# A change to a kernel

A Trainium2 kernel in raw Bass for eight cores. Each change is traced through the code before it is run; then its result is given, and at the end why.

## The inputs

From the reference program:

~~~python
D_MODEL = 1024
BATCH = 4
SEQ = 4096
DEPTH = 1
GRID_W = 64
HEAD_DIM = 64
N_NA_HEADS = D_MODEL // 128
NA_WIDTH = N_NA_HEADS * HEAD_DIM
WIN_H = 8
WIN_W = 16
N_FOURIER_GROUPS = 4
FOURIER_WIDTH = D_MODEL // 2
FOURIER_GROUP_DIM = FOURIER_WIDTH // N_FOURIER_GROUPS
IN_WIDTH = 3 * NA_WIDTH + FOURIER_WIDTH + 2 * D_MODEL
D_FF = 4 * D_MODEL
N_MOD = 6
EPS = 1e-6
def setup_inputs(seed: int = 0) -> dict:
    key = jax.random.key(seed)
    ks = jax.random.split(key, 18)
    f32 = jnp.float32
    def nrm(k, shape, fan_in):
        return jax.random.normal(k, shape, f32) * (fan_in ** -0.5)
    L = DEPTH
    return {
        "x": jax.random.normal(ks[0], (BATCH, SEQ, D_MODEL), f32),
        "c": jax.random.normal(ks[1], (BATCH, D_MODEL), f32),
        "norm1_w": 1.0 + 0.05 * jax.random.normal(ks[2], (L, D_MODEL), f32),
        "norm2_w": 1.0 + 0.05 * jax.random.normal(ks[3], (L, D_MODEL), f32),
        "w_ada": nrm(ks[4], (L, D_MODEL, N_MOD * D_MODEL), D_MODEL) * 0.5,
        "b_ada": 0.02 * jax.random.normal(ks[5], (L, N_MOD * D_MODEL), f32),
        "w_in": nrm(ks[6], (L, D_MODEL, IN_WIDTH), D_MODEL),
        "b_in": 0.02 * jax.random.normal(ks[7], (L, IN_WIDTH), f32),
        "q_norm_w": 1.0 + 0.05 * jax.random.normal(ks[8], (L, HEAD_DIM), f32),
        "k_norm_w": 1.0 + 0.05 * jax.random.normal(ks[9], (L, HEAD_DIM), f32),
        "rpb": 0.1 * jax.random.normal(ks[10], (L, N_NA_HEADS, 2 * WIN_H - 1, 2 * WIN_W - 1), f32),
        "w_na_out": nrm(ks[11], (L, NA_WIDTH, D_MODEL), NA_WIDTH),
        "w_fn_out": nrm(ks[12], (L, FOURIER_WIDTH, D_MODEL), FOURIER_WIDTH),
        "b_fn_out": 0.02 * jax.random.normal(ks[13], (L, D_MODEL), f32),
        "w_o": nrm(ks[14], (L, D_MODEL, D_MODEL), D_MODEL),
        "w_mlp_in": nrm(ks[15], (L, D_MODEL, D_FF), D_MODEL),
        "w_mlp_out": nrm(ks[16], (L, D_FF, D_MODEL), D_FF),
    }
~~~

## The kernel

This version passes the check below. Parts that the changes do not touch are left out, as marked.

~~~python
import contextlib
import numpy as np
import ml_dtypes
import concourse.bass as bass
import concourse.mybir as mybir
from concourse.bass_utils import run_bass_kernel_spmd
F32 = mybir.dt.float32
BF16 = mybir.dt.bfloat16
AF = mybir.ActivationFunctionType
ALU = mybir.AluOpType
AX = mybir.AxisListType
EPS = 1e-6
KB = 1024
# ... lines 14 to 20 stand in the diff
    qkv = [(kind, idx) for idx in range(4) for kind in "qkv"]
    fold = [x for i in range(8) for x in (qkv[i], ("w", i))] + [("b", 0)] + qkv[8:]
    last = ["q0", "k0", "v0", "q1", "k1", "v1", "q2", "k2", "m0", "q3", "k3", "v2", "K0", "K1", "V0", "K2", "K3", "m1",
            "V1", "v3"]
    groups = [["q0", "q1", "q2", "k0", "q3", "k1", "v0", "k2", "v1", "k3", "v2", "v3"],
              [kind + str(idx) for kind, idx in fold], [kind + str(idx) for kind, idx in qkv], last]
    order = [(g, name) for g, names in enumerate(groups) for name in names]
# ... lines 28 to 31 left out
    for g, pairs in enumerate([((0, 2), (4, 3)), ((0, 4), (9, 5)), ((0, 6), (4, 7)), ((0, 8), (7, 9), (13, 10))]):
        for at, q in pairs:
            i = base[g] + at
            put(i, "S", 2 * q)
            put(i + 1, "S", 2 * q + 1)
# ... lines 37 to 45 left out
    for p in range(len(order) + LAG):
        steps += inject.get(p, [])
        if p < len(order):
# ... lines 49 to 51 left out
            steps.append(("P", p, kind, idx, o, j if kind in "qk" else -1, o not in seen))
# ... lines 53 to 59 left out
def filler():
# ... lines 61 to 63 left out
    for M in range(8):
        b = 2 + 11 * M
        if M < 6:
            fill[b + 1].append(("S", 22 + 2 * M))
            fill[b + 4].append(("S", 23 + 2 * M))
            fill[b + 6].append(("L", 11 + M))
            fill[b + 7].append(("D", 11 + M))
        for t, h, at in ((0, 0, 1), (0, 1, 3), (1, 0, 7), (1, 1, 9)):
            fill[b + at].append(("V", M, t, h, 0))
            fill[b + at + 1].append(("V", M, t, h, 1))
        for t, e, at in ((0, 0, 6), (0, 1, 7), (1, 0, 11), (1, 1, 12)):
# ... lines 75 to 85 left out
def build_program():
    nc = bass.Bass("TRN2", target_bir_lowering=False)
    def din(name, shape, dt=F32):
        return nc.dram_tensor(name, list(shape), dt, kind="ExternalInput").ap()
# ... lines 90 to 96 left out
    btab_d = din("btab", [128, 8 * BT_HEAD])
# ... lines 98 to 119 left out
    PROJ = [s for s in STEPS if s[0] == "P"]
# ... lines 121 to 129 left out
    ITEMS = [(lp, h) for lp in range(16) for h in range(8)]
    FILL = filler()
    STEPS16 = [(qt, tb) for qt in range(4) for tb in range(4)]
    BEG, END, EVA, EVD = {}, {}, {}, {}
    def use_ends(key, by_act):
        END[key] = len(END) + 1
        if by_act:
            EVA[key] = len(EVA) + 1
        else:
            EVD[key] = len(EVD) + 1
    for it in range(129):
        for f in FILL[it]:
            if f[0] == "V":
                if f[4] == 0:
                    BEG[f[:4]] = len(BEG)
                else:
                    use_ends(f[:4], True)
            elif f[0] in "TXmZ":
                BEG[f] = len(BEG)
                use_ends(f, f[0] == "X" and f[3] == 1)
        if it < 128 and it % 8 == 3 and it >= 8 or it == 127:
            BEG[("att", it // 8 - 1 if it < 127 else 15)] = len(BEG)
            use_ends(("att", it // 8 - 1 if it < 127 else 15), False)
    AT = {n: key for key, n in BEG.items()}
    es = contextlib.ExitStack()
    with es:
        arena = es.enter_context(nc.sbuf_tensor("arena", [128, ARENA_BYTES // 2], BF16))
        PS_all = es.enter_context(nc.psum_tensor("ps_all", [128, 4096], F32))
        def sem(name):
            return es.enter_context(nc.semaphore(name))
        def V(off, shape, dt):
            n = int(np.prod(shape[1:]))
            esz = 2 if dt == BF16 else 4
            off = int(off)
            assert off % 4 == 0 and off + n * esz <= ARENA_BYTES, (off, shape)
            v = arena[0:shape[0], off // 2:(off + n * esz) // 2]
            if dt == F32:
                v = v.bitcast(F32)
            if len(shape) == 3:
                v = v.rearrange("p (a b) -> p a b", a=shape[1])
            elif len(shape) == 4:
                v = v.rearrange("p (a b c) -> p a b c", a=shape[1], b=shape[2])
            return v
        def bank(k):
            return PS_all[:, k * 512:(k + 1) * 512]
        def pair(k):
            return PS_all[:, k * 1024:(k + 1) * 1024]
        def bank_bf(k):
            return bank(k).bitcast(BF16)
        def bc(ap, shape):
            return ap.to_broadcast(list(shape))
# ... lines 181 to 198 left out
        brow = V(3 * KB, [128, 512], BF16)
        gate1_bc = V(4 * KB, [128, 1024], F32)
        gate2_bc = V(8 * KB, [128, 1024], F32)
        screp = V(12 * KB, [128, 8, 128], BF16)
        wada_buf = [V((14 + i * 8) * KB, [128, 8, 512], BF16) for i in range(4)]
        hT_own = V(14 * KB, [128, 8, 2048], BF16)
        qT = V(46 * KB, [128, 4, 2048], BF16)
# ... lines 206 to 212 stand in the diff
        wuT = V(171 * KB, [128, 4, 1024], BF16)
        wada2 = V(171 * KB, [128, 8, 512], BF16)
        xin = [V((179 + i * 4) * KB, [128, 1024], F32) for i in range(3)]
        junk = V(191 * KB, [128, 1024], BF16)
        kf = [V(o * KB, [128, 512], F32) for o in (193, 195)]
# ... lines 218 to 229 stand in the diff
        XC_OFF = [155 * KB, 155 * KB + 2560, 155 * KB + 5120, 187 * KB, 187 * KB + 2560]
        Xc = [V(o, [128, 2, 512], BF16) for o in XC_OFF]
        Tc = [V(o + 2048, [128, 2, 128], BF16) for o in XC_OFF]
        twb = V(205 * KB, [128, 128], BF16)
        YT = V(80 * KB, [128, 4, 2048], BF16)
        Zv = YT.rearrange("p g (b c l) -> p c (g b) l", b=4, c=64)
        WgA = [V(o * KB, [128, 8, 256], BF16) for o in (171, 175, 163, 167)]
        WgB = [V(o * KB, [128, 8, 256], BF16) for o in (143, 139, 131, 135)]
        Wna = V(147 * KB, [128, 4, 1024], BF16)
        Wfn = V(179 * KB, [128, 4, 1024], BF16)
        stga = [V(o * KB, [128, 512], F32) for o in (187, 191)]
        stgb = [V(o * KB, [128, 512], F32) for o in (189, 84)]
        mT = V(96 * KB, [128, 8, 2048], BF16)
        sa = [V((62 + i * 2) * KB, [128, 512], F32) for i in range(2)]
        sbg = [V((66 + i * 2) * KB, [128, 512], F32) for i in range(2)]
        t1 = [V((70 + i * 2) * KB, [128, 512], F32) for i in range(2)]
# ... lines 246 to 253 stand in the diff
        h2T = V(14 * KB, [128, 8, 2048], BF16)
# ... lines 255 to 261 stand in the diff
        s_win = {k: sem(f"w{k}_in") for k in "qrkvw"}
        s_ss, s_lnx = sem("x_ss"), sem("x_ln")
        s_x, s_rst, s_xs = [sem(f"x_in{i}") for i in range(3)], sem("x_rstd"), sem("xs_ready")
        s_tp, s_tpe = sem("tp_done"), sem("hT_ready")
# ... lines 266 to 272 stand in the diff
        s_wna, s_wg, s_wf, s_wfn = sem("wna_in"), [sem(f"wg_in{i}") for i in range(4)], [sem("wf_in0"), sem("wf_in1")], sem("wfn_ready")
        s_mg, s_sa, s_sb, s_t1, s_t2, s_m = sem("mg_mm"), sem("sig_a"), sem("sig_b"), sem("mg_t1"), sem("mg_t2"), sem("mT_ready")
        s_so, s_wo = [sem("wo_in0"), sem("wo_in1")], sem("wo_ready")
        s_xr, s_C, s_acc = [sem(f"xr_in{i}") for i in range(4)], sem("wo_mm"), sem("acc_x1")
        s_xs2, s_tp2, s_h2 = sem("xs2_ready"), sem("tp2_done"), sem("h2T_ready")
        s_w1 = [sem("w1_in0"), sem("w1_in1")]
        s_st2, s_w2 = [sem("w2_in0"), sem("w2_in1")], sem("w2_ready")
# ... lines 280 to 293 stand in the diff
            def mod2(out, i):
                if i in (0, 1, 6, 7):
                    for kc in range(8):
                        ins = e.matmul(out, lhsT=screp[:, kc, :], rhs=wada2[:, kc, :], start=(kc == 0), stop=(kc == 7))
                else:
                    for cb in range(4):
# ... lines 300 to 320 left out
            for nb in range(4):
                e.wait_ge(s_wa[nb], 16)
                for cb in range(4):
                    for kc in range(8):
                        ins = e.matmul(bank(7)[:, nb * 4 + cb:nb * 4 + cb + 1],
# ... lines 326 to 328 left out
            for s in STEPS:
# ... lines 330 to 332 left out
                elif s[0] == "P":
# ... lines 334 to 336 left out
                    if p >= 6:
                        old = PROJ[p - 6]
                        if old[5] >= 0:
                            e.wait_ge(s_qk, old[5] + 1)
# ... lines 341 to 346 left out
                    out = bank(1 + p % 6)
# ... lines 348 to 368 left out
                    ins.then_inc(s_pj)
                elif s[0] == "Q":
                    j = s[1]
                    n = 512 if QK[j][4] < 4 else 256
                    e.wait_ge(s_sq, j + 1)
                    if j >= 1:
# ... lines 375 to 391 stand in the diff
                e.wait_ge(s_fin, 2 * lp + 2)
                spare_free(e, key)
                tpa = spare(key).bitcast(BF16)
                attf = att[lp % 2].rearrange("p a b -> p (a b)")
                for hp in range(4):
                    ins = e.transpose(out=tpa[:, hp * 128:(hp + 1) * 128], in_=attf[:, hp * 128:(hp + 1) * 128],
                                      identity=ident)
                ins.then_inc(s_mu)
            def fill(f):
# ... lines 401 to 411 left out
                elif f[0] == "V":
                    _, M, t, h, part = f
                    key = f[:4]
                    if part == 0:
                        if h == 1 and t == 0:
                            e.wait_ge(s_mD, EVD[("T", M, 1)])
                        spare_free(e, key)
                    for kc in range(4 * part, 4 * part + 4):
                        lhsT = hTs[M % 2][:, kc, t * 128:(t + 1) * 128] if h == 1 else hT_own[:, kc, 2 * M + t::16]
                        ins = e.matmul(spare(key), lhsT=lhsT, rhs=Wup[:, kc, :], start=(kc == 0), stop=(kc == 7))
# ... lines 422 to 433 left out
                elif f[0] == "Z":
                    k1 = f[1]
                    c, sl = k1 % 32 // 2, k1 % 2
                    rows = slice(64 if k1 == 32 else 0, 64 if k1 == 0 else 128)
# ... lines 438 to 442 left out
                    for g in range(4):
                        gs = slice(g * 128, (g + 1) * 128)
# ... lines 445 to 447 left out
                        if k1 == 0:
                            ins = e.matmul(zo, lhsT=brow[64:65, gs], rhs=twb[64:65, :], start=False, stop=True)
                    ins.then_inc(s_mu)
            e.wait_ge(s_qk, NQ)
            e.wait_ge(s_kw, NK)
            e.wait_ge(s_pe_ev, len(EVP))
# ... lines 454 to 468 stand in the diff
                    att_tp(lp - 1)
# ... lines 470 to 476 stand in the diff
            for it in range(32):
                oc, tb = it // 4, it % 4
                kb = 4 * (it % 2)
                cols = slice(tb * 512, (tb + 1) * 512)
                oA = slice(oc * 128, (oc + 1) * 128)
                oG = slice((oc % 2) * 128, (oc % 2 + 1) * 128)
                if it % 8 == 0:
                    e.wait_ge(s_wg[it // 8], 32)
                if it >= 2:
                    e.wait_ge(s_t2, it - 1)
                for kc in range(8):
                    e.matmul(bank(kb), lhsT=WgA[oc // 2][:, kc, oG], rhs=hT_own[:, kc, cols], start=(kc == 0), stop=(kc == 7))
                for kc in range(8):
                    e.matmul(bank(kb + 1), lhsT=WgB[oc // 2][:, kc, oG], rhs=hT_own[:, kc, cols], start=(kc == 0),
                             stop=(kc == 7))
                for hp in range(4):
                    e.matmul(bank(kb + 2), lhsT=Wna[:, hp, oA], rhs=attT[:, hp, cols], start=(hp == 0),
                             stop=(hp == 3))
                for gq in range(4):
                    ins = e.matmul(bank(kb + 3), lhsT=Wfn[:, gq, oA], rhs=YT[:, gq, cols], start=(gq == 0),
                                   stop=(gq == 3))
                ins.then_inc(s_mg)
            def tp2(q):
                e.wait_ge(s_xs2, 2 * q + 2)
                for half in range(2):
                    b = 2 * q + half
                    if b >= 2:
                        e.wait_ge(s_h2, b - 1)
                    for k in range(4):
                        for t in range(2):
                            kc = 4 * half + k
# ... lines 508 to 517 stand in the diff
                    hc = slice(half * 512, (half + 1) * 512)
                    for oc in range(8):
# ... lines 520 to 536 stand in the diff
                    ins.then_inc(s_u)
            def down(i):
                qt, tb = STEPS16[i]
                if tb == 0:
                    e.wait_ge(s_w2, 8 * (qt + 1))
                e.wait_ge(s_a, 8 * (i + 1))
                for tl in range(4):
                    for half in range(2):
                        n = 8 * i + 2 * tl + half
                        if n >= 4:
                            e.wait_ge(s_ac2, n - 3)
                        hc = slice(half * 512, (half + 1) * 512)
                        for fc in range(8):
# ... lines 550 to 561 stand in the diff
            def square(n):
                e.wait_ge(s_x[n % 3], 16 * (n // 3 + 1))
                e.activation(out=junk, in_=xin[n % 3], func=AF.Square, accum_out=stat[:, n:n + 1]).then_inc(s_ss)
            def rnorm(q):
                st = stat[:, 2 * q:2 * q + 2]
                e.wait_ge(s_ss, 2 * q + 2)
                e.activation(out=st, in_=st, func=AF.Ln, scale=1.0, bias=eps1k).then_inc(s_lnx)
                e.wait_ge(s_lnx, q + 1)
                e.activation(out=st, in_=st, func=AF.Exp, scale=-0.5).then_inc(s_rst)
# ... lines 571 to 579 left out
            for s in STEPS:
                if s[0] == "S":
# ... lines 582 to 585 left out
                elif s[0] == "P" and s[5] >= 0:
# ... lines 587 to 592 left out
                    e.activation(out=sq[j % 3][:, 0:n], in_=bank(1 + p % 6)[:, 0:n], func=AF.Square,
                                 bias=bin_pp[:, bcol:bcol + 1], scale=1.0).then_inc(s_sq)
                elif s[0] == "Q":
                    j = s[1]
                    n = 512 if QK[j][4] < 4 else 256
                    rs = rstd[j % 2][:, 0:n]
                    e.wait_ge(s_bn, j + 1)
                    if j >= 2:
                        e.wait_ge(s_qk, j - 1)
                    e.activation(out=rs, in_=bank(7)[:, 0:n], func=AF.Ln, scale=1.0, bias=eps64).then_inc(s_ln)
                    e.wait_ge(s_ln, j + 1)
                    e.activation(out=rs, in_=rs, func=AF.Exp, scale=-0.5).then_inc(s_rs)
# ... lines 605 to 617 stand in the diff
                    square(f[1])
                elif f[0] == "L":
                    rnorm(f[1])
                elif f[0] == "V" and f[4] == 1:
                    _, M, t, h, _ = f
                    e.wait_ge(s_mu, END[f[:4]])
                    if M >= 1:
# ... lines 625 to 632 left out
                elif f[0] == "Z":
                    k1 = f[1]
                    w = 1 if k1 in (0, 32) else 2
                    zin = spare(f).rearrange("p (b s g l) -> p b s g l", b=2, s=2, l=8)
                    e.wait_ge(s_mu, END[f])
                    if k1 == 0:
                        e.wait_ge(s_PV, 96)
# ... lines 640 to 649 stand in the diff
                fill(f)
            for it in range(32):
                oc, kb, st = it // 4, 4 * (it % 2), it % 2
                e.wait_ge(s_mg, it + 1)
                if it >= 2:
                    e.wait_ge(s_t2, it - 1)
                e.activation(out=sa[st], in_=bank(kb), func=AF.Sigmoid, bias=bin_pp[:, 16 + oc:17 + oc],
                             scale=1.0).then_inc(s_sa)
                e.activation(out=sbg[st], in_=bank(kb + 1), func=AF.Sigmoid, bias=bin_pp[:, 24 + oc:25 + oc],
                             scale=1.0).then_inc(s_sb)
            e.wait_ge(s_wo, 8)
            for g in range(16):
                st = stat[:, 40 + g:41 + g]
                e.wait_ge(s_acc, g + 1)
                e.activation(out=junk2, in_=acc[g], func=AF.Square, accum_out=st).then_inc(s_ak)
# ... lines 665 to 669 left out
                e.activation(out=st, in_=st, func=AF.Exp, scale=-0.5).then_inc(s_ak)
# ... lines 671 to 674 left out
                e.activation(out=xs2[g % 4], in_=acc[g], func=AF.Copy, scale=st).then_inc(s_xs2)
            for n in range(128):
# ... lines 677 to 679 left out
                e.activation(out=sqf[n % 2], in_=bank(n % 4), func=AF.Square).then_inc(s_sqf)
        def dve_program(e):
# ... lines 682 to 686 left out
            e.scalar_tensor_tensor(out=kw8, in0=qkw[:, 1:2], scalar=8.0, in1=qkw[:, 0:1], op0=ALU.mult, op1=ALU.mult)
            e.tensor_scalar(out=n1w32, in0=n1w, scalar1=32.0, scalar2=None, op0=ALU.mult)
            e.tensor_scalar(out=n2w32, in0=n2w, scalar1=32.0, scalar2=None, op0=ALU.mult)
# ... lines 690 to 694 left out
            def scale_x(q):
# ... lines 696 to 700 left out
                for n in (2 * q, 2 * q + 1):
                    e.tensor_scalar(out=xs[n % 4], in0=xin[n % 3], scalar1=stat[:, n:n + 1], scalar2=None,
                                    op0=ALU.mult).then_inc(s_xs)
# ... lines 704 to 706 left out
            e.tensor_tensor(out=ppx[:, 0:16], in0=bank(7)[:, 0:16], in1=bada_pp[:, 0:16], op=ALU.add).then_inc(s_vk)
            own += 1
            e.wait_ge(s_vk, own)
            e.scalar_tensor_tensor(out=gs1, in0=ppx[:, 8:16], scalar=1.0, in1=n1w32, op0=ALU.add,
                                   op1=ALU.mult).then_inc(s_m1)
# ... lines 712 to 723 left out
            for s in STEPS:
                if s[0] == "D":
                    scale_x(s[1])
                elif s[0] == "B":
# ... lines 728 to 731 left out
                    for k in range(4):
                        kc = 4 * half + k
                        tp = bank_bf(b if b < 4 else 0)
                        ins = e.tensor_scalar(out=dst[:, kc, :], in0=tp[:, k * 256:(k + 1) * 256],
                                              scalar1=gs1[:, kc:kc + 1], scalar2=sh1[:, kc:kc + 1], op0=ALU.mult,
                                              op1=ALU.add)
                    ins.then_inc(s_tpe)
                elif s[0] == "P":
# ... lines 740 to 744 left out
                    if kind == "v":
                        e.tensor_copy(out=Vaug[:, 4 * o + idx, :, 0:64],
                                      in_=bank(k).rearrange("p (a b) -> p a b", a=8)).then_inc(s_pe_ev)
                    elif kind == "w":
                        e.tensor_copy(out=Wup[:, idx, :], in_=bank(k)).then_inc(s_pe_ev)
                    elif kind == "b":
                        e.tensor_copy(out=brow[64:65, :], in_=bank(k)[64:65, :]).then_inc(s_pe_ev)
                    else:
                        mod2(bank(k), idx, s_pe_ev)
                elif s[0] == "Q":
# ... lines 755 to 758 left out
                    e.wait_ge(s_rs, j + 1)
                    if kind == "q":
                        dst = qT[:, idx, o * 512:o * 512 + n]
                    else:
                        i = KJ.index(j)
                        dst = kf[i % 2][:, 0:n]
                        if i >= 2:
# ... lines 766 to 781 stand in the diff
                e.wait_ge(s_PV, 8 * lp + 4 * half + 4)
                if lp >= 2:
                    e.wait_ge(s_fin, 2 * lp - 2)
                e.reciprocal(out=rec[lp % 2][:, hs], in_=Ops[half][:, :, 64]).then_inc(s_rec)
            def att_norm(lp, half):
                hs = slice(half * 4, half * 4 + 4)
# ... lines 788 to 790 left out
                e.tensor_tensor(out=att[lp % 2][:, hs, :], in0=Ops[half][:, :, 0:64],
                                in1=bc(rec[lp % 2][:, hs].unsqueeze(2), [128, 4, 64]), op=ALU.mult).then_inc(s_fin)
            def att_out(lp):
                key = ("att", lp)
                e.wait_ge(s_mu, END[key])
                e.tensor_tensor(out=attT[:, :, lp * 128:(lp + 1) * 128],
                                in0=spare(key).bitcast(BF16)[:, 0:512].rearrange("p (a b) -> p a b", a=4),
                                in1=bc(bin_pp[:, 8:12].unsqueeze(2), [128, 4, 128]), op=ALU.add).then_inc(s_mD)
            def fill(f):
                if f[0] == "T":
# ... lines 801 to 808 left out
                    for k in range(4):
                        kc = 4 * half + k
                        ins = e.tensor_scalar(out=hTs[M % 2][:, kc, :], in0=tp[:, k * 256:(k + 1) * 256],
                                              scalar1=gs1[:, kc:kc + 1], scalar2=sh1[:, kc:kc + 1], op0=ALU.mult,
# ... lines 813 to 829 left out
                    e.wait_ge(s_zB, ZORD.index(k1) + 1)
                    e.tensor_copy(out=zcols(k1)[0:65], in_=zin[0:65, 0, 0:w]).then_inc(s_mD)
                elif f[0] == "F":
                    r = f[1]
                    e.wait_ge(s_wf[r % 2], 32 * (r // 2 + 1))
                    e.scalar_tensor_tensor(out=Wfn[:, r // 2, (r % 2) * 512:(r % 2 + 1) * 512], in0=stgb[r % 2], scalar=svec,
# ... lines 836 to 849 stand in the diff
                    att_norm(lp - 1, 1)
                for f in FILL[it]:
                    fill(f)
                if h == 3 and lp > 0:
                    att_out(lp - 1)
            att_rec(15, 1)
# ... lines 856 to 860 left out
            e.scalar_tensor_tensor(out=gs2, in0=ppx[:, 24:32], scalar=1.0, in1=n2w32, op0=ALU.add,
                                   op1=ALU.mult).then_inc(s_m2)
            for it in range(32):
                oc, kb, st = it // 4, 4 * (it % 2), it % 2
                e.wait_ge(s_sa, it + 1)
                if it >= 2:
                    e.wait_ge(s_m, it - 1)
                e.tensor_tensor(out=t1[st], in0=bank(kb + 2), in1=sa[st], op=ALU.mult).then_inc(s_t1)
                e.wait_ge(s_sb, it + 1)
                e.scalar_tensor_tensor(out=t2[st].rearrange("p (l c) -> p l c", l=8),
                                       in0=bank(kb + 3).rearrange("p (c l) -> p l c", l=8),
                                       scalar=bfn_pp[:, oc:oc + 1], in1=sbg[st].rearrange("p (l c) -> p l c", l=8),
                                       op0=ALU.add, op1=ALU.mult).then_inc(s_t2)
            e.wait_ge(s_m2, 1)
            def h2(q):
                for half in range(2):
                    b = 2 * q + half
                    e.wait_ge(s_tp2, b + 1)
                    for k in range(4):
                        kc = 4 * half + k
                        ins = e.tensor_scalar(out=h2T[:, kc, q * 256:(q + 1) * 256],
                                              in0=bank_bf(4 + half)[:, k * 256:(k + 1) * 256],
                                              scalar1=gs2[:, kc:kc + 1], scalar2=sh2[:, kc:kc + 1], op0=ALU.mult,
                                              op1=ALU.add)
                    ins.then_inc(s_h2)
            for g in range(16):
                e.wait_ge(s_C, g + 1)
                e.wait_ge(s_xr[g % 4], 16 * (g // 4 + 1))
# ... lines 889 to 895 stand in the diff
                for fc in range(8):
                    n = 8 * i + fc
                    e.wait_ge(s_sqf, n + 1)
# ... lines 899 to 904 stand in the diff
                qt, tb = STEPS16[i]
                for tl in range(4):
                    for half in range(2):
                        n, g = 8 * i + 2 * tl + half, 4 * tb + tl
                        hc = slice(half * 512, (half + 1) * 512)
                        e.wait_ge(s_d, n + 1)
                        if qt >= 1 and tl == 0 and half == 0:
                            e.wait_ge(s_ac2, 8 * (i - 4) + 8)
                        e.tensor_tensor(out=acc[g][:, hc], in0=bank(4 + n % 4), in1=acc[g][:, hc], op=ALU.add).then_inc(s_ac2)
        def pool_program(e):
# ... lines 915 to 919 left out
            for i, kind in ((1, "k"), (2, "v")):
                for hf in range(2):
                    ks = slice(4 * hf, 4 * hf + 4)
# ... lines 923 to 925 left out
            for s in STEPS:
                if s[0] == "P":
                    p = s[1]
                    if p == 4:
                        e.wait_ge(s_pj, 4)
                        for hf in range(2):
                            gs = slice(2 * hf, 2 * hf + 2)
                            e.dma_start(out=wuT[:, gs, :], in_=wuT_v[:, gs, :]).then_inc(s_win["w"], 16)
# ... lines 934 to 940 stand in the diff
                    elif p - 1 in PM:
                        e.wait_ge(s_pj, p)
                        wada2_in(1 + PM.index(p - 1))
                elif s[0] == "Q" and s[1] in KJ:
                    j = s[1]
                    i, (_, p, _, idx, o, _, _) = KJ.index(j), QK[j]
                    n = 512 if o < 4 else 256
                    e.wait_ge(s_qk, j + 1)
                    e.tensor_scalar(out=kT[:, idx, o * 512:o * 512 + n], in0=kf[i % 2][:, 0:n], scalar1=kw8, scalar2=None,
                                    op0=ALU.mult).then_inc(s_kw)
# ... lines 951 to 969 left out
            e.wait_ge(s_PV, 128)
            e.wait_ge(s_mD, len(EVD))
            nwo = 0
            for it in range(32):
                e.wait_ge(s_t1, it + 1)
                e.wait_ge(s_t2, it + 1)
                e.tensor_tensor(out=mT[:, it // 4, (it % 4) * 512:(it % 4 + 1) * 512], in0=t1[it % 2], in1=t2[it % 2],
                                op=ALU.add).then_inc(s_m)
                if it % 3 == 2 and nwo < 8:
                    e.wait_ge(s_so[nwo % 2], 16 * (nwo // 2 + 1))
                    e.tensor_tensor(out=Wo[:, nwo, :], in0=stgo[nwo % 2], in1=gate1_bc, op=ALU.mult).then_inc(s_wo)
                    nwo += 1
            def w1(qt):
                for kc in range(8):
                    e.dma_start(out=W1q[qt % 2][:, kc, :],
                                in_=w1_v[:, kc, qt * 1024:(qt + 1) * 1024]).then_inc(s_w1[qt % 2], 16)
            def w2(qt, fc):
                i = qt * 8 + fc
                e.wait_ge(s_st2[i % 2], 16 * (i // 2 + 1))
                e.tensor_tensor(out=W2q[qt % 2][:, fc, :], in0=stg2[i % 2], in1=gate2_bc, op=ALU.mult).then_inc(s_w2)
            e.wait_ge(s_mg, 32)
# ... lines 991 to 995 left out
            for qt in range(1, 4):
                if qt >= 2:
                    e.wait_ge(s_u, 32 * (qt - 1))
                w1(qt)
                if qt >= 2:
                    e.wait_ge(s_d, 32 * (qt - 1))
                for fc in range(8):
                    w2(qt, fc)
        def sp_program(e):
# ... lines 1005 to 1025 left out
            def wfn_in(r):
                if r >= 2:
                    e.wait_ge(s_wfn, r - 1)
                cs = slice((r % 2) * 512, (r % 2 + 1) * 512)
# ... lines 1030 to 1054 left out
                cols_in(c)
            e.wait_ge(s_mu, END[("Z", ZORD[-1])])
            for i in range(8):
                if i >= 2:
                    e.wait_ge(s_wo, i - 1)
                e.dma_start(out=stgo[i % 2], in_=wo_v[:, i, :]).then_inc(s_so[i % 2], 16)
            def w2_in(i):
# ... lines 1062 to 1074 stand in the diff
                w2_in(i)
            for n in range(48, 64):
                e.wait_ge(s_ac2, 2 * n + 2)
                e.dma_start(out=out_d[(n - 48) * 128:(n - 47) * 128, :], in_=acc[n - 48]).then_inc(s_out, 16)
            e.wait_ge(s_out, 16 * 16)
        with nc.Block() as block:
            @block.tensor
# ... lines 1082 to 1098 left out
def _bias_tables(rpb, hf):
    R = _rows(hf)
    tab = np.full((128, 8, BT_HEAD), NEG, np.float32)
# ... lines 1102 to 1106 left out
    for n, (lp, m) in enumerate([(0, m) for m in range(6, 2, -1)] + [(2, m) for m in range(4, -6, -1)]):
        for a in range(2):
            e = m % 2
            krow, qrow = R[2 * lp + e + m + a], R[2 * lp + e]
            rs = min(max(qrow - 4, 0), 56)
            if not (rs <= krow <= rs + 7):
                continue
# ... lines 1114 to 1120 stand in the diff
        return _DFT_CACHE[hf]
    R = _rows(hf)
    frow = np.zeros((128, 2, 2, 2, 64))
    kp = np.arange(64)
    for i in range(128):
        for h in range(2):
# ... lines 1127 to 1130 left out
    frow = frow.reshape(128, 512)
# ... lines 1132 to 1148 left out
    tw = tw[:32].reshape(16, 2, 128, 128).transpose(0, 2, 1, 3).reshape(16, 128, 256)
    res = [t.astype(ml_dtypes.bfloat16) for t in (frow, np.ascontiguousarray(tw), twb.reshape(1, 128))]
    _DFT_CACHE[hf] = res
    return res
def _pp(v, n):
    return np.ascontiguousarray(np.asarray(v, np.float32).reshape(n, 128).T)
_NC_CACHE = {}
def make_in_maps(inputs):
# ... lines 1157 to 1169 left out
    w_fn = f("w_fn_out")[0].reshape(4, 128, 1024)
    w_in = f("w_in")[0]
    shared = {
        "w_ada": np.ascontiguousarray(f("w_ada")[0]),
        "b_ada": np.ascontiguousarray(f("b_ada")[0].reshape(1, 6144)),
        "w_in": np.ascontiguousarray(w_in),
        "wu_t": np.ascontiguousarray(w_in[:, 1536:2048].T),
        "w_na": np.ascontiguousarray(f("w_na_out")[0]),
        "wfn_a": np.ascontiguousarray(w_fn[:, ia].reshape(512, 1024)),
        "wfn_b": np.ascontiguousarray(w_fn[:, ib].reshape(512, 1024)),
        "w_o": np.ascontiguousarray(f("w_o")[0]),
        "w1": np.ascontiguousarray(f("w_mlp_in")[0]),
        "w2": np.ascontiguousarray(f("w_mlp_out")[0]),
    }
    qkw = np.stack([np.tile(f("q_norm_w")[0], 2), np.tile(f("k_norm_w")[0], 2)], axis=1)
    btabs = [_bias_tables(rpb, hf) for hf in range(2)]
    in_maps = []
    for core in range(8):
        b, hf = core // 2, core % 2
        R = _rows(hf)
        xl = np.ascontiguousarray(x[b].reshape(64, 64, 1024)[R].reshape(4096, 1024))
# ... lines 1191 to 1193 left out
        m["smalls"] = np.ascontiguousarray(np.concatenate(
            [_pp(c[b], 8), _pp(f("norm1_w")[0], 8), _pp(f("norm2_w")[0], 8), _pp(f("b_ada")[0], 48),
             _pp(f("b_in")[0], 32), _pp(f("b_fn_out")[0], 8), qkw, svec], axis=1))
        m["cst"] = np.ascontiguousarray(np.concatenate(
            [np.eye(128), bones, fc, frow.astype(np.float64)], axis=1).astype(ml_dtypes.bfloat16))
        m["btab"] = btabs[hf]
# ... lines 1200 to 1202 left out
def assemble(results, dtype=np.float32):
    out = np.empty((4, 4096, 1024), dtype)
    for core in range(8):
        b, hf = core // 2, core % 2
        R = _rows(hf)[:32]
        o = np.asarray(results[core]["out"]).reshape(32, 64, 1024)
        out[b].reshape(64, 64, 1024)[R] = o
    return out
def kernel(**inputs):
# ... lines 1212 to 1215 left out
    res = run_bass_kernel_spmd(nc, in_maps, core_ids=list(range(8)))
    return assemble(res.results)
~~~

## The check

Each version is built for the chip and then run in the instruction-level simulator with its race detector on. The run must end, and the outputs must be finite and agree with the reference within bounds. A version can fail by a data race, a semaphore race, a deadlock, NaN or inf, wrong values, a read of memory that it has not written, or a refusal by the build. The simulator fills memory that was never written with NaN and refuses most reads of bytes that still belong to an earlier tile.

## Change 1, to the kernel above

~~~diff
--- before.py
+++ after.py
@@ -14,7 +14,7 @@
 ARENA_BYTES = 206 * KB
 NEG = -30000.0
 LAG = 2
-BT_PARTS = (((0, 0, 256), (256, 384, 256)), ((0, 128, 128), (128, 384, 384)), ((0, 256, 640),))
+BT_PARTS = (((0, 1280, 256, 256), (256, 128, 256, 512)), ((0, 1408, 128, 256), (128, 128, 384, 512)))
 BT_HEAD = 896
 ZORD = [0, 32] + list(range(1, 32))
 def phase_a_steps():
@@ -206,7 +206,8 @@
         kT = V(62 * KB, [128, 4, 2304], BF16)
         hTh = V(80 * KB, [128, 8, 256], BF16)
         Vaug = V(86 * KB, [128, 18, 8, 65], BF16)
-        btab = V(105 * KB, [128, 8, BT_HEAD], BF16)
+        btab = V(105 * KB, [128, 4, 2 * BT_HEAD], BF16)
+        btab_h = V(105 * KB, [128, 8, BT_HEAD], BF16)
         Wqkv = [V((131 + i * 8) * KB, [128, 8, 512], BF16) for i in range(3)]
         xs = [V((155 + i * 2) * KB, [128, 1024], BF16) for i in range(4)]
         Wup = V(163 * KB, [128, 8, 512], BF16)
@@ -218,12 +219,11 @@
         rstd = [V((199 + i * 2) * KB, [128, 512], F32) for i in range(2)]
         sq = [V((203 + i) * KB, [128, 512], BF16) for i in range(3)]
         attT = V(46 * KB, [128, 4, 2048], BF16)
-        tmpS = [V(193 * KB + i * 1280, [128, 640], BF16) for i in range(3)]
-        Pb = [V(193 * KB + (3 + i) * 1280, [128, 640], BF16) for i in range(4)]
+        tmpS = [V(119 * KB + i * 2560, [128, 1280], BF16) for i in range(2)]
+        Pb = [V(193 * KB + i * 2560, [128, 1280], BF16) for i in range(3)]
         att = [V(202 * KB + i * KB, [128, 8, 64], BF16) for i in range(2)]
         rec = [V(204 * KB + i * 32, [128, 8], F32) for i in range(2)]
-        Ops = [bank(4)[:, 0:260].rearrange("p (a b) -> p a b", a=4),
-               bank(5)[:, 0:260].rearrange("p (a b) -> p a b", a=4)]
+        Ops = [bank(b)[:, 0:260].rearrange("p (a b) -> p a b", a=4) for b in (3, 4)]
         hTs = [V((131 + i * 4) * KB, [128, 8, 256], BF16) for i in range(2)]
         Vb = [V((80 + i) * KB, [128, 512], BF16) for i in range(4)]
         X1b = [V((139 + i * 2) * KB, [128, 2, 512], BF16) for i in range(2)]
@@ -246,8 +246,8 @@
         t2 = [V((74 + i * 2) * KB, [128, 512], F32) for i in range(2)]
         stgo = [V((155 + i * 4) * KB, [128, 1024], F32) for i in range(2)]
         Wo = V(187 * KB, [128, 8, 1024], BF16)
-        acc = [V((131 + 4 * g if g < 8 else 62 + 4 * (g - 8) if g < 12 else 80 + 4 * (g - 12)) * KB, [128, 1024], F32)
-               for g in range(16)]
+        acc = [V(o * KB, [128, 1024], F32)
+               for o in [155, 159] + list(range(131, 155, 4)) + list(range(62, 78, 4)) + list(range(80, 96, 4))]
         W1q = [V(46 * KB, [128, 8, 1024], BF16), V(96 * KB, [128, 8, 1024], BF16)]
         W2q = [V(163 * KB, [128, 8, 1024], BF16), V(112 * KB, [128, 8, 1024], BF16)]
         stg2 = [V((179 + i * 4) * KB, [128, 1024], F32) for i in range(2)]
@@ -255,7 +255,7 @@
         xs2 = [V(o * KB, [128, 1024], BF16) for o in (128, 78, 203, 6)]
         junk2 = V(4 * KB, [128, 1024], BF16)
         aTq = [V((187 + i * 8) * KB, [128, 8, 512], BF16) for i in range(2)]
-        sqf = [V(o * KB, [128, 512], F32) for o in (128, 203)]
+        sqf = [V(o * KB, [128, 512], F32) for o in (128, 78)]
         s_cst, s_sm, s_gbc = sem("cst_in"), sem("smalls_in"), sem("gbc_in")
         s_wa, s_sc, s_rep = [sem(f"wada_in{i}") for i in range(4)], sem("silu"), sem("silu_rep")
         s_mod, s_m1, s_vk, s_ak = sem("mod1_mm"), sem("mod1_ready"), sem("dve_own"), sem("act_own")
@@ -266,7 +266,7 @@
         s_pj, s_pe_ev = sem("proj_done"), sem("proj_out")
         s_sq, s_bn, s_ln, s_rs, s_qk, s_kw = sem("qk_sq"), sem("qk_sum"), sem("qk_ln"), sem("qk_rstd"), sem("qk_normed"), sem("k_weighted")
         s_twb, s_bt, s_bte, s_wa2, s_m2 = sem("twb_in"), [sem(f"btab_in{i}") for i in range(8)], sem("btab_exp"), sem("wada2_in"), sem("mod2_ready")
-        s_S, s_ex, s_P, s_PV = sem("scores"), sem("exp"), sem("probs"), sem("pv")
+        s_S, s_S5, s_ex, s_P, s_PV = sem("scores"), sem("scores_fifth"), sem("exp"), sem("probs"), sem("pv")
         s_rec, s_fin = sem("att_rec"), sem("att_norm")
         s_mu, s_mA, s_mD = sem("spare_mm"), sem("spare_act"), sem("spare_dve")
         s_x1w, s_xc, s_zB = [sem("x1_out0"), sem("x1_out1")], [sem(f"xc_in{i}") for i in range(5)], sem("z_lower")
@@ -280,14 +280,16 @@
         s_u, s_sqf, s_a, s_d, s_ac2, s_out = sem("up_mm"), sem("up_sq"), sem("up_act"), sem("down_mm"), sem("acc_add"), sem("out_done")
         def spare_free(e, key):
             n = BEG[key]
-            if n >= 2:
-                old = AT[n - 2]
+            if n >= 3:
+                old = AT[n - 3]
                 if old in EVA:
                     e.wait_ge(s_mA, EVA[old])
                 else:
                     e.wait_ge(s_mD, EVD[old])
         def spare(key):
-            return bank(6 + BEG[key] % 2)
+            return bank(5 + BEG[key] % 3)
+        def pos(t, jj):
+            return 512 * t + 128 * jj if jj < 4 else 1024 + 128 * t
         def zcols(k1):
             return Zv[:, k1:k1 + 1] if k1 in (0, 32) else Zv[:, k1:65 - k1:64 - 2 * k1]
         def pe_program(e):
@@ -375,17 +377,22 @@
                         e.wait_ge(s_ln, j)
                     e.matmul(bank(7)[:, 0:n], lhsT=bones, rhs=sq[j % 3][:, 0:n], start=True,
                              stop=True).then_inc(s_bn)
-            def scores(it):
-                lp, h = ITEMS[it]
-                c1, hp = max(lp + 2, 3), h // 2
-                if it >= 2:
-                    e.wait_ge(s_ex, it)
-                for jj in range(4 if lp < 2 else 5):
+            def scores(i):
+                lp, h = ITEMS[2 * i]
+                c1, hp, nt = max(lp + 2, 3), h // 2, 4 if lp < 2 else 5
+                if i >= 1:
+                    e.wait_ge(s_ex, i)
+                for u in range(nt):
                     for t in range(2):
+                        jj = u if t == 1 or nt == 4 else (u - 1) % 5
                         pr = slice(64 * t, 64 * t + 64)
-                        ins = e.matmul(pair(t)[:, jj * 128:(jj + 1) * 128],
+                        if t == 1 and jj == 4:
+                            e.wait_ge(s_S5, i - 7)
+                        ins = e.matmul(PS_all[:, pos(t, jj):pos(t, jj) + 128],
                                        lhsT=kT[pr, hp, (c1 - jj) * 128:(c1 - jj + 1) * 128],
                                        rhs=qT[pr, hp, lp * 128:(lp + 1) * 128], start=True, stop=True)
+                        if t == 0 and jj == 4:
+                            ins.then_inc(s_S5)
                 ins.then_inc(s_S)
             def att_tp(lp):
                 key = ("att", lp)
@@ -454,15 +461,15 @@
             scores(0)
             for it, (lp, h) in enumerate(ITEMS):
                 if it % 2 == 0 and it + 2 < 128:
-                    scores(it + 2)
+                    scores(it // 2 + 1)
                 for f in FILL[it]:
                     fill(f)
-                e.wait_ge(s_P, it + 1)
+                e.wait_ge(s_P, it // 2 + 1)
                 if h % 4 == 0 and lp >= 1:
                     e.wait_ge(s_fin, 2 * (lp - 1) + h // 4 + 1)
                 c1, nt = max(lp + 2, 3), 4 if lp < 2 else 5
                 for jj in range(nt):
-                    ins = e.matmul(Ops[h // 4][:, h % 4, :], lhsT=Pb[it % 4][:, jj * 128:(jj + 1) * 128],
+                    ins = e.matmul(Ops[h // 4][:, h % 4, :], lhsT=Pb[it // 2 % 3][:, pos(it % 2, jj):pos(it % 2, jj) + 128],
                                    rhs=Vaug[:, c1 - jj, h, :], start=(jj == 0), stop=(jj == nt - 1))
                 ins.then_inc(s_PV)
                 if h == 3 and lp > 0:
@@ -470,7 +477,7 @@
             att_tp(15)
             for f in FILL[128]:
                 fill(f)
-            e.wait_ge(s_ex, 128)
+            e.wait_ge(s_ex, 64)
             e.wait_ge(s_wna, 16)
             e.wait_ge(s_wfn, 8)
             e.wait_ge(s_mD, len(EVD))
@@ -508,10 +515,11 @@
                             ins = e.transpose(out=bank_bf(4 + half)[:, k * 256 + t * 128:k * 256 + (t + 1) * 128],
                                               in_=xs2[(2 * q + t) % 4][:, kc * 128:(kc + 1) * 128], identity=ident)
                     ins.then_inc(s_tp2)
-            e.wait_ge(s_t2, 32)
-            e.wait_ge(s_m, 32)
+            e.wait_ge(s_t2, 31)
             e.wait_ge(s_wo, 8)
             for g in range(16):
+                if g % 4 == 0:
+                    e.wait_ge(s_m, 29 + g // 4)
                 if g >= 2:
                     e.wait_ge(s_acc, g - 1)
                 for half in range(2):
@@ -520,17 +528,22 @@
                         ins = e.matmul(pair(g % 2)[:, hc], lhsT=mT[:, oc, g * 128:(g + 1) * 128], rhs=Wo[:, oc, hc],
                                        start=(oc == 0), stop=(oc == 7))
                 ins.then_inc(s_C)
+                if g == 3:
+                    e.wait_ge(s_t2, 32)
                 if g >= 3 and g % 2 == 1:
                     tp2((g - 3) // 2)
-            tp2(7)
             def up(i):
                 qt, tb = STEPS16[i]
                 if tb == 0:
                     e.wait_ge(s_w1[qt % 2], 128 * (qt // 2 + 1))
+                if qt == 0:
+                    e.wait_ge(s_h2, 4 * tb + 4)
                 for fc in range(8):
                     n = 8 * i + fc
                     if n >= 4:
                         e.wait_ge(s_a, n - 3)
+                    else:
+                        e.wait_ge(s_acc, 15 + n // 2)
                     for kc in range(8):
                         ins = e.matmul(bank(n % 4), lhsT=W1q[qt % 2][:, kc, fc * 128:(fc + 1) * 128],
                                        rhs=h2T[:, kc, tb * 512:(tb + 1) * 512], start=(kc == 0), stop=(kc == 7))
@@ -550,12 +563,13 @@
                             ins = e.matmul(bank(4 + n % 4), lhsT=aTq[i % 2][:, fc, tl * 128:(tl + 1) * 128],
                                            rhs=W2q[qt % 2][:, fc, hc], start=(fc == 0), stop=(fc == 7))
                         ins.then_inc(s_d)
-            e.wait_ge(s_acc, 16)
-            e.wait_ge(s_h2, 16)
             up(0)
+            tp2(7)
             for i in range(16):
                 if i + 1 < 16:
                     up(i + 1)
+                if i == 0:
+                    e.wait_ge(s_h2, 16)
                 down(i)
         def act_program(e):
             own = 0
@@ -605,13 +619,13 @@
                 elif s[0] == "E":
                     h = s[1]
                     e.wait_ge(s_bt[h], 16)
-                    e.activation(out=btab[:, h, :], in_=btab[:, h, :], func=AF.Exp).then_inc(s_bte)
-            def exp(it):
-                nk = 512 if it < 16 else 640
-                e.wait_ge(s_S, it // 2 + 1)
-                if it >= 3:
-                    e.wait_ge(s_P, it - 2)
-                e.activation(out=tmpS[it % 3][:, 0:nk], in_=pair(it % 2)[:, 0:nk], func=AF.Exp).then_inc(s_ex)
+                    e.activation(out=btab_h[:, h, :], in_=btab_h[:, h, :], func=AF.Exp).then_inc(s_bte)
+            def exp(i):
+                nk = 1024 if i < 8 else 1280
+                e.wait_ge(s_S, i + 1)
+                if i >= 2:
+                    e.wait_ge(s_P, i - 1)
+                e.activation(out=tmpS[i % 2][:, 0:nk], in_=PS_all[:, 0:nk], func=AF.Exp).then_inc(s_ex)
             def fill(f):
                 if f[0] == "S":
                     e.wait_ge(s_ss, f[1])
@@ -640,10 +654,9 @@
                     e.activation(out=zcols(k1)[64:128], in_=zin[64:128, 1, 0:w], func=AF.Copy).then_inc(s_zB)
             e.wait_ge(s_qk, NQ)
             exp(0)
-            exp(1)
             for it in range(128):
-                if it + 2 < 128:
-                    exp(it + 2)
+                if it % 2 == 0 and it + 2 < 128:
+                    exp(it // 2 + 1)
                 for f in FILL[it]:
                     fill(f)
             for f in FILL[128]:
@@ -766,16 +779,22 @@
                             e.wait_ge(s_kw, i - 1)
                     e.scalar_tensor_tensor(out=dst, in0=bank(1 + p % 6)[:, 0:n], scalar=bin_pp[:, bcol:bcol + 1],
                                            in1=rstd[j % 2][:, 0:n], op0=ALU.add, op1=ALU.mult).then_inc(s_qk)
-            def probs(it):
-                lp, h = ITEMS[it]
-                e.wait_ge(s_ex, it + 1)
-                if it < 8:
-                    e.wait_ge(s_bte, h + 1)
-                if it >= 4:
-                    e.wait_ge(s_PV, it - 3)
-                for a, b, nk in BT_PARTS[min(lp, 2)]:
-                    ins = e.tensor_tensor(out=Pb[it % 4][:, a:a + nk], in0=tmpS[it % 3][:, a:a + nk],
-                                          in1=btab[:, h, b:b + nk], op=ALU.mult)
+            def probs(i):
+                lp, h = ITEMS[2 * i]
+                S, P, tab = tmpS[i % 2], Pb[i % 3], btab[:, h // 2]
+                e.wait_ge(s_ex, i + 1)
+                if i < 4:
+                    e.wait_ge(s_bte, h + 2)
+                if i >= 3:
+                    e.wait_ge(s_PV, 2 * i - 4)
+                if lp >= 2:
+                    ins = e.tensor_tensor(out=P, in0=S, in1=tab[:, 0:1280], op=ALU.mult)
+                else:
+                    S2, P2 = [a[:, 0:1024].rearrange("p (t n) -> p t n", t=2) for a in (S, P)]
+                    for a, b, n, step in BT_PARTS[lp]:
+                        T2 = tab[:, b - b % step:b - b % step + 2 * step].rearrange("p (t n) -> p t n", t=2)
+                        ins = e.tensor_tensor(out=P2[:, :, a:a + n], in0=S2[:, :, a:a + n],
+                                              in1=T2[:, :, b % step:b % step + n], op=ALU.mult)
                 ins.then_inc(s_P)
             def att_rec(lp, half):
                 hs = slice(half * 4, half * 4 + 4)
@@ -836,14 +855,13 @@
                                            in1=stga[r % 2], op0=ALU.mult, op1=ALU.add).then_inc(s_wfn)
             e.wait_ge(s_qk, NQ)
             probs(0)
-            probs(1)
             for it, (lp, h) in enumerate(ITEMS):
                 if h == 4:
                     att_rec(lp, 0)
                 if h == 0 and lp >= 1:
                     att_rec(lp - 1, 1)
-                if it + 2 < 128:
-                    probs(it + 2)
+                if h % 2 == 0 and it + 2 < 128:
+                    probs(it // 2 + 1)
                 if h == 4:
                     att_norm(lp, 0)
                 if h == 0 and lp >= 1:
@@ -889,7 +907,6 @@
                 e.tensor_tensor(out=acc[g], in0=pair(g % 2), in1=acc[g], op=ALU.add).then_inc(s_acc)
                 if g >= 3 and g % 2 == 1:
                     h2((g - 3) // 2)
-            h2(7)
             def relu2(i):
                 if i >= 2:
                     e.wait_ge(s_d, 8 * (i - 1))
@@ -899,6 +916,7 @@
                     e.scalar_tensor_tensor(out=aTq[i % 2][:, fc, :], in0=bank(n % 4), scalar=0.0, in1=sqf[n % 2],
                                            op0=ALU.is_gt, op1=ALU.mult).then_inc(s_a)
             relu2(0)
+            h2(7)
             for i in range(16):
                 if i + 1 < 16:
                     relu2(i + 1)
@@ -934,7 +952,7 @@
                     elif p in (16, 20):
                         e.wait_ge(s_pj, p)
                         for h in range(p - 16, p - 12):
-                            e.dma_start(out=btab[:, h, :], in_=btab_d[:, h * BT_HEAD:(h + 1) * BT_HEAD]).then_inc(s_bt[h], 16)
+                            e.dma_start(out=btab_h[:, h, :], in_=btab_d[:, h * BT_HEAD:(h + 1) * BT_HEAD]).then_inc(s_bt[h], 16)
                     elif p == PWB + 2:
                         e.wait_ge(s_pj, PWB + 1)
                         wada2_in(0)
@@ -1062,13 +1080,15 @@
                 if i >= 2:
                     e.wait_ge(s_w2, i - 1)
                 e.dma_start(out=stg2[i % 2], in_=w2_v[:, i, :]).then_inc(s_st2[i % 2], 16)
-            e.wait_ge(s_mg, 32)
-            e.wait_ge(s_m, 32)
             e.wait_ge(s_wo, 8)
             for g in range(16):
+                if g == 8:
+                    e.wait_ge(s_m, 32)
                 if g >= 4:
                     e.wait_ge(s_acc, g - 3)
                 e.dma_start(out=acc[g], in_=x_d[g * 128:(g + 1) * 128, :]).then_inc(s_xr[g % 4], 16)
+                if g == 1:
+                    e.wait_ge(s_mg, 32)
                 if g % 2 == 1:
                     w2_in(g // 2)
             for i in range(8, 32):
@@ -1114,7 +1134,9 @@
             vals = rpb[:, krow - qrow + 7, :][:, cidx]
             blk = np.where(colok[None], vals, NEG).astype(np.float32)
             tab[a * 64:(a + 1) * 64, :, n * 64:(n + 1) * 64] = blk.transpose(1, 0, 2)
-    return np.ascontiguousarray(tab.reshape(128, 8 * BT_HEAD))
+    tab = tab.reshape(128, 4, 2, BT_HEAD)
+    return np.ascontiguousarray(np.concatenate(
+        [tab[..., a:b].reshape(128, 4, 2 * (b - a)) for a, b in ((256, 768), (768, 896), (0, 256))], axis=2).reshape(128, 8 * BT_HEAD))
 _DFT_CACHE = {}
 def _dft_tables(hf):
     if hf in _DFT_CACHE:
~~~

### Trace

1. Hunks in order.
- `BT_PARTS` becomes 4-tuples for lp 0 and 1 only.
- `btab` becomes `[128, 4, 1792]` at 105 KB, with alias `btab_h`.
- `tmpS`: two tiles of 2560 B at 119 KB. `Pb`: three at 193 KB. `Ops`: banks 3 and 4.
- `acc` is reordered so tiles 0 and 1 sit at 155 and 159 KB. `sqf` is at 128 and 78 KB.
- New semaphore `s_S5`. The spare ring becomes banks 5 to 7, and `pos` is new.
- `scores`, `exp` and `probs` run per head pair; PV indexing follows, and the `s_ex` target becomes 64.
- Wo: waits are split. Up: starts before `tp2(7)`. DVE: `h2(7)` moves after `relu2(0)`.
- SP: `acc` loads start earlier. Host: table columns are permuted.

2. Score PSUM. `pos(0,0..3)` gives columns 0..511 (bank 0), `pos(1,0..3)` gives 512..1023 (bank 1), and jj = 4 gives 1024 and 1152, both bank 2. The two t values use partitions 0-63 and 64-127, hence different row tiles, and the Trainium skill's PSUM page says such writes to one bank must be synchronised. For nt = 5, t = 0 takes jj = 4,0,1,2,3 and t = 1 takes 0,1,2,3,4. The t = 0 write to bank 2 is the first instruction and increments `s_S5`; the t = 1 write is the last and waits on `s_S5, i - 7`. The first such i is 8 (lp 2): wait 1, count 1. At i = 63, wait 56, count 56. The increment precedes the wait on the queue, so there is neither collision nor hang. For nt = 4, bank 2 is untouched and `exp` reads only 1024 columns.

3. Reuse of that single score buffer. `scores(i)` waits `s_ex` i, so `exp(i-1)` has read it. `exp(i)` waits `s_S` i+1, carried by the last matmul; matmuls complete in program order. `exp` runs for i = 0, then it//2+1 at even it up to 124: 64 in all, matching `s_ex, 64`.

4. `tmpS` and `Pb`. `exp(i)` waits `s_P, i - 1`, so `probs(i-2)` has read slot i%2. `probs(3)` waits `s_PV` 2: items 0 and 1 read `Pb[0]`. `probs(63)` waits 122: items 120 and 121, pair 60, the same slot. PV of item it waits `s_P` it//2+1, and its `pos(it % 2, jj)` matches the score layout. At it = 4, DVE's `att_rec` waits `s_PV` 4, needing pairs 0 and 1, both issued earlier. No cycle there.

5. Who owns the bytes? `btab` takes 14336 B, 105 to 119 KB; `tmpS` takes 119 to 124 KB. Printed neighbours include `Wqkv` from 131 KB and later `mT` at 96 to 128 KB. Pool's first `mT` write follows `e.wait_ge(s_PV, 128)`, so every `probs` is over. `Pb` covers 193 to 200.5 KB, over `kf` and `rstd`. Could `probs(0)` overwrite `kf` while Pool reads it? It waits `s_ex` 1, hence `s_S` 1, and PE waited `s_kw, NK` first.

6. The table. The host lays each pair out as columns 256:768 for both heads (0..1023), 768:896 (1024..1279), then 0:256 (1280..1791). For lp ≥ 2, `tab[:, 0:1280]` matches the score layout exactly. For lp 0: b = 1280, step 256 gives old columns 0..255; b = 128, step 512 gives 384..639, as `(256, 384, 256)` had. For lp 1: 1408 % 256 = 128 gives 128..255; the second part gives 384..767. All equal the old parts. A pair spans `btab_h` chunks h and h+1, and the wait `s_bte, h + 2` covers both. The operands are `[128,2,n]`, each starting at partition 0.

7. Spare ring. Bank 5 + n%3 with `AT[n - 3]` frees the matching tile. A V group spanning two fills stays open, but the old n-2 wait was stricter, so the new one cannot add a cycle. Could the looser ring expose a data buffer? `hTs` is guarded by `EVD[("T", M, 1)]`, and evictions wait `s_mu` counts from an in-order PE. The Xc and wf loads are partly left out. `YT` over `Vaug`: `s_PV` still counts items, and groups 0 to 9 are finished at 96.

8. `Ops` in banks 3 and 4: PV at h%4 == 0 waits `s_fin`, and `att_rec` waits for the four heads. Merge trip 1 uses banks 4 to 7; `att_tp(15)` waited `s_fin` 32, and `s_mD` covers DVE evictions. The final fill lists are left out, so the kind of the last three spare uses is not printed; an ACT-only eviction there would matter, but Z keys end on DVE.

9. Wo start. `s_t2` 31 frees banks 0 to 3 (trip 30); DVE order makes trip 30's `t1` earlier, and `t1` and `t2` waited for both sigmoids. g = 0 reads columns 0..127 of all oc, the last being trip 28: `s_m` 29. g = 4, 8, 12 need trips 29, 30, 31: 30, 31, 32. All match. `tp2` uses banks 4 and 5 after `s_t2, 32`.

10. Early `acc` loads. 155 to 163 KB held `stgo`; `s_wo` 8 means its reads are done. g = 2..7 cover 131 to 155 KB (`WgB`, `Wna`) after `s_mg` 32. `w2_in(0)` over `Wfn` comes after that same wait. g = 8..11 cover sa, sbg, t1, t2 after `s_m` 32. g = 12..15 cover `YT`, which PE finished reading by `s_mg` 32. `s_m` 32 needs no later load, so no hang.

11. MLP start. `up(0)` waits `s_h2` 4, which is q 0 and 1, columns 0..511. Banks 0,1 wait `s_acc` 15 and banks 2,3 wait 16: the readers g = 14 and g = 15. `sqf` overlays `xs2[0]` and `xs2[1]`, last read by `tp2(6)`, which precedes `up(0)` on PE. `tp2(7)` reads `xs2[2]` and `xs2[3]`, at 203 and 6 KB, untouched by `sqf`; this explains the move. `aTq` over `Wo` is written only after up matmuls, which follow all Wo reads.

12. Is the reordering circular? PE: `tp2(6)`, `up(0)`, `tp2(7)`, `up(1)`, `s_h2` 16, `down(0)`. DVE: `h2(6)`, `relu2(0)`, `h2(7)`, `relu2(1)`. ACT finishes all `xs2` before `sqf`. Each wait points to something earlier. `down(0)` enters banks 4 and 5 only after `s_h2` 16.

13. Weighing. Nothing printed fails. The riskiest new access is the shared bank 2 from two row tiles, closed by `e.wait_ge(s_S5, i - 7)`. The remaining risk is a left-out wait on `s_S`, `s_ex` or `s_P` with an old count, or an ordering that leaned on the tighter spare ring. The forecast is a pass.

Verdict before the run: it passes the check (chance of passing: 86 in 100).

### Result

The version passed the check. It also gave the right result on a Trainium2 chip.

## Why change 1 passed

A near version failed with a data race:

~~~text
PsumBankConflict: PSUM bank conflict (core 0): PE WRITE(ps_all) and the earlier PE WRITE(ps_all) both use PSUM bank 2, partitions 0-31, and nothing orders them: the earlier instruction is PE instruction #1026 and engine PE is only synchronized with PE instructions through #1000. PSUM collision: two Tensor Engine matmuls from different row tiles (stationary operands at SBUF partitions 0 and 64, tiling mode 64x128) write the same PSUM bank quadrant (partitions 0-127 and 0-127) without ordering. The PE array runs different row tiles of one tiling mode concurrently; on trn2 this is NRT error 1004 (PSUM_COLLISION) at 4 or more fp32 columns per matmul and silently wrong sums at 1-2 columns.
[cut]
~~~

From that version to this one:

~~~diff
--- before.py
+++ after.py
@@ -267,5 +267,5 @@
         s_sq, s_bn, s_ln, s_rs, s_qk, s_kw = sem("qk_sq"), sem("qk_sum"), sem("qk_ln"), sem("qk_rstd"), sem("qk_normed"), sem("k_weighted")
         s_twb, s_bt, s_bte, s_wa2, s_m2 = sem("twb_in"), [sem(f"btab_in{i}") for i in range(8)], sem("btab_exp"), sem("wada2_in"), sem("mod2_ready")
-        s_S, s_ex, s_P, s_PV = sem("scores"), sem("exp"), sem("probs"), sem("pv")
+        s_S, s_S5, s_ex, s_P, s_PV = sem("scores"), sem("scores_fifth"), sem("exp"), sem("probs"), sem("pv")
         s_rec, s_fin = sem("att_rec"), sem("att_norm")
         s_mu, s_mA, s_mD = sem("spare_mm"), sem("spare_act"), sem("spare_dve")
@@ -383,12 +383,15 @@
                 if i >= 1:
                     e.wait_ge(s_ex, i)
-                for u in range(nt + 1):
+                for u in range(nt):
                     for t in range(2):
-                        jj = u - t
-                        if 0 <= jj < nt:
-                            pr = slice(64 * t, 64 * t + 64)
-                            ins = e.matmul(PS_all[:, pos(t, jj):pos(t, jj) + 128],
-                                           lhsT=kT[pr, hp, (c1 - jj) * 128:(c1 - jj + 1) * 128],
-                                           rhs=qT[pr, hp, lp * 128:(lp + 1) * 128], start=True, stop=True)
+                        jj = u if t == 1 or nt == 4 else (u - 1) % 5
+                        pr = slice(64 * t, 64 * t + 64)
+                        if t == 1 and jj == 4:
+                            e.wait_ge(s_S5, i - 7)
+                        ins = e.matmul(PS_all[:, pos(t, jj):pos(t, jj) + 128],
+                                       lhsT=kT[pr, hp, (c1 - jj) * 128:(c1 - jj + 1) * 128],
+                                       rhs=qT[pr, hp, lp * 128:(lp + 1) * 128], start=True, stop=True)
+                        if t == 0 and jj == 4:
+                            ins.then_inc(s_S5)
                 ins.then_inc(s_S)
             def att_tp(lp):
~~~

It most easily breaks in `scores`. The change packs a head pair into banks 0 to 2, and `pos` sends both jj = 4 blocks to bank 2: columns 1024 and 1152. Their operands start at partitions 0 and 64, hence two row tiles. In the version before, `pair(t)` kept the two t values in separate banks.

The PSUM page states that software must order different row tiles writing one bank; completing in program order does not make them safe. The near version wrote bank 2 at u = 4 (t = 0) and u = 5 (t = 1), with one matmul between and no wait. Its message names bank 2, PE against PE, operands at 0 and 64, and synchronization only through #1000, short of #1026. The message does not name the loop indices; the two jj = 4 matmuls are the likely pair.

Here `(u - 1) % 5` issues t = 0's block first of ten, and t = 1's comes last, with eight matmuls between. That spacing alone orders nothing. `ins.then_inc(s_S5)` fires on completion, and `e.wait_ge(s_S5, i - 7)` holds the second write. Counts fit: i = 8 waits for 1, i = 63 for 56. For nt = 4 bank 2 is not written. The simulator passed it, and a separate chip run gave the right result.

The trace in hindsight. The forecast was right. Step 2 decided it: it found the shared bank, both row tiles, and the count of 1 at i = 8 and 56 at i = 63; the near version's message names that same bank and those start partitions. Step 8 rested on left-out fill lists ("the kind of the last three spare uses is not printed"), step 7 on partly unseen Xc and wf loads, and step 13 kept a doubt about left-out waits with an old count. For this version the passing check answers these, as far as the simulator sees; the chip run is separate evidence of right values.

To carry over. When a change packs PE outputs into fewer PSUM banks, list which row tiles write each bank; where two different row tiles of one tiling mode share a bank quadrant, look for a wait before the second matmul that shows the first complete (here on a semaphore incremented by the first), or an explicit drain, since issue order is not enough.
